# A change to a kernel

A Trainium2 kernel in raw Bass for eight cores. Each change is traced through the code before it is run; then its result is given, and at the end why.

## The inputs

From the reference program:

~~~python
D_MODEL = 1024
BATCH = 16
SEQ = 2048
DEPTH = 1
EPS = 1e-6
POOL_WINDOWS = (2, 4, 8, 16)
N_POOL_GROUPS = len(POOL_WINDOWS)
POOL_WIDTH = D_MODEL // 2
POOL_GC = POOL_WIDTH // N_POOL_GROUPS
HEAD_DIM = 64
N_Q_HEADS = (D_MODEL // 2) // HEAD_DIM
N_KV_HEADS = 2
GROUP = N_Q_HEADS // N_KV_HEADS
ATTN_WIDTH = N_Q_HEADS * HEAD_DIM
KV_WIDTH = N_KV_HEADS * HEAD_DIM
WINDOW = 128
BLOCK = 128
NEG_INF = -1e30
ROPE_THETA = 500000.0
ROT_DIM = HEAD_DIM // 4
N_BRANCHES = 2
GATE_WIDTH = N_BRANCHES * D_MODEL
IN_SPLITS = (POOL_WIDTH, POOL_WIDTH + ATTN_WIDTH, POOL_WIDTH + ATTN_WIDTH + KV_WIDTH,
             POOL_WIDTH + ATTN_WIDTH + 2 * KV_WIDTH)
IN_WIDTH = POOL_WIDTH + ATTN_WIDTH + 2 * KV_WIDTH + GATE_WIDTH
D_FF = 4 * D_MODEL
def setup_inputs(seed: int = 0) -> dict:
    key = jax.random.key(seed)
    ks = jax.random.split(key, 16)
    nrm = jax.random.normal
    f32 = jnp.float32
    def gain(k):
        return 1.0 + 0.1 * nrm(k, (DEPTH, D_MODEL), f32)
    return {
        "x": nrm(ks[0], (BATCH, SEQ, D_MODEL), f32),
        "g_mix_pre": gain(ks[1]),
        "w_in": nrm(ks[2], (DEPTH, D_MODEL, IN_WIDTH), f32) * D_MODEL ** -0.5,
        "b_in": 0.02 * nrm(ks[3], (DEPTH, IN_WIDTH), f32),
        "w_pool": nrm(ks[4], (DEPTH, N_POOL_GROUPS, POOL_GC, POOL_GC), f32) * POOL_GC ** -0.5,
        "pool_scale": 1.0 + 0.1 * nrm(ks[5], (DEPTH, POOL_WIDTH), f32),
        "attn_sinks": 0.5 * nrm(ks[6], (DEPTH, N_Q_HEADS), f32),
        "w_branch_pool": nrm(ks[7], (DEPTH, POOL_WIDTH, D_MODEL), f32) * POOL_WIDTH ** -0.5,
        "w_branch_attn": nrm(ks[8], (DEPTH, ATTN_WIDTH, D_MODEL), f32) * ATTN_WIDTH ** -0.5,
        "w_out": nrm(ks[9], (DEPTH, D_MODEL, D_MODEL), f32) * D_MODEL ** -0.5,
        "g_mix_post": gain(ks[10]),
        "g_mlp_pre": gain(ks[11]),
        "w_up": nrm(ks[12], (DEPTH, D_MODEL, D_FF), f32) * D_MODEL ** -0.5,
        "w_down": nrm(ks[13], (DEPTH, D_FF, D_MODEL), f32) * D_FF ** -0.5,
        "g_mlp_post": gain(ks[14]),
    }
~~~

## The kernel

This version passes the check below. Parts that the changes do not touch are left out, as marked.

~~~python
import contextlib
import numpy as np
import concourse.bass as bass
import concourse.mybir as mybir
from concourse.bass_utils import run_bass_kernel_spmd
F32 = mybir.dt.float32
BF16 = mybir.dt.bfloat16
I32 = mybir.dt.int32
AF = mybir.ActivationFunctionType
ALU = mybir.AluOpType
AX = mybir.AxisListType
NCORES = 8
# ... lines 13 to 16 left out
T = 512
NT = TOK_PER_CORE // T
LAST = NT - 1
EPS = 1e-6
ROPE_THETA = 500000.0
MAGIC = 12582912.0
# ... lines 23 to 30 stand in the diff
        self.known = known
        self.seen = {}
        self.value = {}
        self.sem = {}
    def inc(self, sem, *key, by=1):
        self.value[sem] = self.value.get(sem, 0) + by
        self.seen[(sem,) + key] = (sem, self.value[sem])
        return self.sem[sem], by
    def same(self, sem, *key, as_):
        self.seen[(sem,) + key] = self.seen[as_]
    def ge(self, sem, *key):
        name, value = self.known[(sem,) + key] if self.known is not None else ("c_dve", 1)
        return self.sem[name], value
def build_once(known):
    nc = bass.Bass("TRN2", target_bir_lowering=False, dynamic_dma_scratch_size=4096)
    es = contextlib.ExitStack()
    ev = Events(known)
    inc, same, ge = ev.inc, ev.same, ev.ge
# ... lines 49 to 52 left out
    w_u = din("w_u", [128, 8, 512])
    w_mix = din("w_mix", [8, 128, 3072])
    w_pool = din("w_pool", [128, 4, 128])
    w_out = din("w_out", [128, 8, 1024])
    w_up = din("w_up", [32, 128, 1024])
    w_down = din("w_down", [32, 128, 1024])
# ... lines 59 to 69 left out
    s_wup = scratch("s_wup", [32, 128, 1024], BF16)
    s_wdn = scratch("s_wdn", [32, 128, 1024], BF16)
# ... lines 72 to 83 left out
    def sb(name, shape, dt):
        t = at(name, shape, dt, place[0])
        place[0] = (end[0] + 31) // 32 * 32
        return t
    zone_up = place[0]
    wqkv = sb("wqkv", [128, 8, 768], BF16)
    wu = sb("wu", [128, 8, 512], BF16)
    xin = sb("xin", [128, 2, 1024], F32)
    htok = sb("htok", [128, 2, 1024], BF16)
    up = sb("up", [128, 4, 528], F32)
    ptmp = sb("ptmp", [128, 2, 528], F32)
# ... lines 95 to 101 stand in the diff
    vb = sb("vb", [128, 8, 128], BF16)
    place[0] = zone_up + 65536
    zone_mix = place[0]
    wmix = sb("wmix", [128, 8, 3072], BF16)
    zone_dn = zone_mix + 32768
    hT = sb("hT", [128, 3, 8, 512], BF16)
    wout = sb("wout", [128, 8, 1024], BF16)
# ... lines 109 to 131 left out
    maskp_i = sb("maskp_i", [128, 128], I32)
    maskc = sb("maskc", [128, 128], BF16)
    maskp = sb("maskp", [128, 128], BF16)
    wpool = sb("wpool", [128, 4, 128], BF16)
# ... lines 136 to 144 stand in the diff
    tmpc = sb("tmpc", [128, 16], F32)
    wup = at("wup", [128, 32, 8, 128], BF16, zone_up)
# ... lines 147 to 162 left out
    pa = es.enter_context(nc.psum_tensor("pa", [128, 1024], F32))
    pb = es.enter_context(nc.psum_tensor("pb", [128, 1024], F32))
    ps = es.enter_context(nc.psum_tensor("ps", [128, 2, 2, 256], F32))
    pt = es.enter_context(nc.psum_tensor("pt", [128, 512], F32))
    pv = es.enter_context(nc.psum_tensor("pv", [128, 512], F32))
    ps_bank = [ps[:, n, :, :].rearrange("p a b -> p (a b)") for n in range(2)]
# ... lines 169 to 171 left out
    pt16 = bank16(6)
    ps_alt = pa[:, :].rearrange("p (k g n) -> p k g n", k=2, g=2)
    tmpn = gt[:].rearrange("p a b n -> p a (b n)")
    diffs = (diff_even, diff_odd)
    wpoolf = gt[:, 0, 0, :].rearrange("p (g c) -> p g c", g=4)
# ... lines 177 to 183 stand in the diff
        ev.sem[name] = es.enter_context(nc.semaphore("d_" + name))
    PRE, POST, MLP, FF = range(4)
# ... lines 186 to 198 stand in the diff
        r0 = n * T + b * 128
        return slice(r0, r0 + 128)
    def x_buffer(n, b):
        return xres[:, b % 2, :] if n < 2 and b >= 2 else xin[:, b % 2, :]
    def x_loaded(n, b):
# ... lines 204 to 212 stand in the diff
        return 0 if t < LAST - 1 or (b + LAST - t) % 2 == 0 else 2
    def sync_program(sp):
        def const(out, in_, sem, key=""):
            with nc.allow_non_contiguous_dma(reason="small constant load"):
                sp.dma_start(out=out, in_=in_).then_inc(*inc(sem, key, by=16))
        def load_x(n, b):
# ... lines 219 to 222 left out
            sp.dma_start(out=x_buffer(n, b), in_=x_d[rows(n, b), :]).then_inc(*inc(x_loaded(n, b), n, b, by=16))
        def norm_out(n, b):
            sp.wait_ge(*ge("h", n, b))
            sp.dma_start(out=h_d[rows(n, b), :], in_=htok[:, b % 2, :]).then_inc(*inc("hst%d" % (b % 2), n, b, by=16))
            if n > 1 and n * 4 + b + 2 < NT * 4:
                load_x(*divmod(n * 4 + b + 2, 4))
        def norm_back(n, b):
            sp.wait_ge(*ge("hst%d" % (b % 2), n, b))
            if n >= 3 and b == 0:
                sp.wait_ge(*ge("ga_mm", n - 3, 7))
            s = n % 3
            sp.dma_start_transpose(out=hT[:, s, :, b * 128:(b + 1) * 128], in_=h_d[rows(n, b), :]).then_inc(
                *inc("ht%d" % (s * 4 + b), n, b, by=16))
        def load_res(t, b):
            if t > 0 or b >= 2:
                before = divmod(t * 4 + b - 2, 4)
                sp.wait_ge(*ge("xs%d" % (b % 2), *before))
                sp.wait_ge(*ge("h2", *before))
            else:
                sp.wait_ge(*ge("h", 1, 2 + b))
            sp.dma_start(out=xres[:, b % 2, :], in_=x_d[rows(t, b), :]).then_inc(*inc("rl%d" % (b % 2), t, b, by=16))
        def store_x1(t, b):
            sp.wait_ge(*ge("x1", t, b))
            sp.dma_start(out=x1_d[rows(t, b), :], in_=xres[:, b % 2, :]).then_inc(*inc("xs%d" % (b % 2), t, b, by=16))
        def store_h2(t, b):
# ... lines 248 to 258 stand in the diff
            for b in range(4):
                sp.wait_ge(*ge("hs%d" % (b % 2), t, b))
                sp.dma_start_transpose(out=h2T[:, t % 2, :, b * 128:(b + 1) * 128], in_=h2_d[rows(t, b), :]).then_inc(
                    *inc("h2t%d" % ((t % 2) * 4 + b), t, by=16))
# ... lines 263 to 270 left out
        const(sink8[:], attn_sinks.partition_broadcast(128), "c_small")
        for b in range(4):
            load_x(1, b)
        for b in range(4):
            norm_out(1, b)
# ... lines 276 to 279 left out
            norm_back(1, b)
        const(gpost[:], g_mix_post.partition_broadcast(128), "c_gains", "post")
        const(gpre2[:], g_mlp_pre.partition_broadcast(128), "c_gains")
        for t in range(-1, NT):
# ... lines 284 to 287 left out
            if t == LAST:
                sp.wait_ge(*ge("pv_mm", LAST, 7))
                sp.wait_ge(*ge("diff", LAST, 3))
# ... lines 291 to 294 left out
                load_h2T(0)
            if t >= 1:
# ... lines 297 to 302 stand in the diff
            if t >= 1:
                store_h2(t - 1, 3)
                load_res(t, 1)
            if t == LAST:
                sp.wait_ge(*ge("ba_mm", LAST, 7))
# ... lines 308 to 318 stand in the diff
                if 0 <= t < LAST and b >= 2:
                    store_h2(t, b - 2)
# ... lines 321 to 327 left out
        sp.wait_ge(*ge("mixn", LAST, 3))
        sp.dma_start(out=gpost2[:], in_=g_mlp_post.partition_broadcast(128)).then_inc(*inc("gpost2", by=16))
        def load_xb(t, b):
# ... lines 331 to 333 left out
            elif n < 2:
                sp.wait_ge(*ge("xs%d" % n, LAST, 2 + n))
                sp.wait_ge(*ge("h2", LAST, 2 + n))
# ... lines 337 to 341 left out
            sp.dma_start(out=xb[:, n % 3, :], in_=x1_d[rows(t, b), :]).then_inc(*inc("xb%d" % (n % 3), t, b, by=16))
        for n in range(3):
            load_xb(0, n)
        for t in range(NT):
# ... lines 346 to 349 left out
            for b in range(4):
                n = t * 4 + b
                sp.wait_ge(*ge("y", t, b))
                sp.dma_start(out=y_d[rows(t, b), :], in_=xb[:, n % 3, :]).then_inc(*inc("ys%d" % (n % 3), n, by=16))
# ... lines 354 to 357 left out
    def tensor_program(pe):
# ... lines 359 to 363 left out
        def qkv(n, b):
            take(2, "qkvp", n, b, 2)
            take(3, "qkvp", n, b, 2)
            pe.wait_ge(*(ge("hTc", n, b) if n == 0 else ge("ht%d" % (n % 3 * 4 + b), n, b)))
# ... lines 368 to 381 left out
        def qk_transposes(n, b):
            take(6, "qkev", n, b, 1)
            pe.wait_ge(*ge("rope", n, b, 3))
            pe.wait_ge(*ge("qkvp", n, b, 2))
# ... lines 386 to 388 left out
        def pool_in(n, c):
            take(in_bank(n, c), "u", n, c)
            if c == 0:
                for b in range(1, 4):
                    pe.wait_ge(*(ge("hTc", n, b) if n == 0 else ge("ht%d" % (n % 3 * 4 + b), n, b)))
                if n == 0:
                    pe.wait_ge(*ge("w_u"))
            for k in range(8):
                m = pe.matmul(bank[in_bank(n, c)], lhsT=wu[:, k, c * 128:(c + 1) * 128], rhs=hT[:, n % 3, k, :], start=k == 0, stop=k == 7)
            m.then_inc(*inc("u_mm", n, c))
        def fuse(fo):
            take(0, "fused", fo)
            if fo == 0:
                pe.wait_ge(*ge("c_dve", "wpool"))
            for g in range(4):
                m = pe.matmul(bank[0][:, g * 128:(g + 1) * 128], lhsT=wpool[:, g, :],
                              rhs=wmix[:, fo, 2048 + g * 128:2048 + (g + 1) * 128], start=True, stop=True)
            m.then_inc(*inc("fuse_mm", fo))
        def scores(a, hs):
            tb, h = divmod(hs, 2)
            gb = block(a, hs)
# ... lines 410 to 426 stand in the diff
        def prob_transposes(a, hs):
            take(6, "ptm", a, hs, 1)
            pe.wait_ge(*ge("pn", a, hs))
            for j in range(4):
                m = pe.transpose(pt16[:, j, :], pn[:, j, :], ident[:])
            m.then_inc(*inc("pt_mm", a, hs))
        def values(a, hs):
            h = hs % 2
            gb = block(a, hs)
            take(7, "yat", a, hs)
            pe.wait_ge(*ge("ptm", a, hs, 1))
            parts = ([(ptp, (gb - 1) % 8)] if gb > 0 else []) + [(ptc, gb % 8)]
            for n, (probs, ks) in enumerate(parts):
                for kv in range(2):
                    r0 = kv * 64
                    m = pe.matmul(pv[r0:r0 + 64, h * 256:(h + 1) * 256], lhsT=vb[:, ks, r0:r0 + 64],
                                  rhs=probs[:, 2 * kv:2 * kv + 2, :].rearrange("p j q -> p (j q)"),
                                  start=n == 0, stop=n == len(parts) - 1, tile_position=(0, r0))
                    if n == len(parts) - 1:
                        m.then_inc(*inc("pv_mm", a, hs) if kv == 1 else inc("pv_mm", a, hs, 0))
        def gate(t, fo, i):
            name = ("gp", "ga")[i]
            take(2 + i, name, t, fo)
            if t == 0 and i == 0:
                pe.wait_ge(*ge("w_mix%d" % fo))
            for k in range(8):
                c0 = (k * 2 + i) * 128
                m = pe.matmul(bank[2 + i], lhsT=wmix[:, fo, c0:c0 + 128], rhs=hT[:, t % 3, k, :], start=k == 0, stop=k == 7)
            m.then_inc(*inc(name + "_mm", t, fo))
        def branch(t, fo, i):
            name = ("bp_mm", "ba_mm")[i]
            take(i, "t12", t, fo, i)
            if fo == 0 and i == 0:
                pe.wait_ge(*ge("diff", t, 3))
            if t == 0 and i == 0:
                pe.wait_ge(*ge("fused", fo))
            if fo == 0 and i == 1:
                pe.wait_ge(*ge("yat", t, 7))
            for c in range(4):
                c0 = 2048 + (i * 4 + c) * 128
# ... lines 467 to 469 left out
        def mix_out(t, b):
# ... lines 471 to 474 left out
            if t == 0 and b == 0:
                pe.wait_ge(*ge("w_out"))
# ... lines 477 to 483 left out
        pe.wait_ge(*ge("c_dve", "ident"))
# ... lines 485 to 530 left out
        for t in range(NT):
            for b in range(4):
                pe.wait_ge(*ge("h2t%d" % ((t % 2) * 4 + b), t))
            for j in range(32):
# ... lines 535 to 537 left out
                if t == 0 and j % 4 == 0:
                    pe.wait_ge(*ge("wl%d" % (j // 4)))
# ... lines 540 to 542 left out
            for b in range(4):
# ... lines 544 to 547 left out
                for j in range(32):
                    if b == 0:
                        pe.wait_ge(*ge("act", t, j))
                    if t == 0 and b == 0 and j % 4 == 0:
                        pe.wait_ge(*ge("wl%d" % (8 + j // 4)))
# ... lines 553 to 556 left out
    def scalar_program(sc):
        def pre_square(n, b):
            sc.wait_ge(*ge(x_loaded(n, b), n, b))
            if n > 0 or b >= 2:
                before = divmod(n * 4 + b - 2, 4)
                sc.wait_ge(*(ge("h_tr", *before) if before[0] < 1 else ge("hst%d" % (b % 2), *before)))
            sc.activation(out=htok[:, b % 2, :], in_=x_buffer(n, b), func=AF.Square, scale=1.0 / 32.0,
                          accum_out=stat(PRE, n, b, 0)).then_inc(*inc("presq", n, b))
        def copy_hT(n, b):
            sc.wait_ge(*ge("h_tr", n, b))
            sc.copy(out=hT[:, n, :, b * 128:(b + 1) * 128], in_=bank16(4 + b)).then_inc(*inc("hTc", n, b))
        def pool_in(n, c):
            sc.wait_ge(*ge("u_mm", n, c))
            if n > 0:
                sc.wait_ge(*ge("diff", n - 1, c))
                sc.wait_ge(*ge("halo", n - 1))
            sc.activation(out=up[:, c, 16:528], in_=bank[in_bank(n, c)], func=AF.Identity, bias=bug[:, c:c + 1]).then_inc(*inc("u", n, c))
        def qk_evict(n, b):
            gb = (n % 4) * 4 + b
            sc.wait_ge(*ge("qk_tr", n, b))
# ... lines 577 to 583 stand in the diff
            if fo >= 2:
                sc.wait_ge(*ge("merged", t, fo - 2))
            elif t > 0:
                sc.wait_ge(*ge("x1", t - 1, 2 + fo))
            sc.activation(out=gt[:, fo % 2, i, :], in_=bank[2 + i], func=AF.Tanh, scale=0.5,
                          bias=bug[:, 4 + i * 8 + fo:5 + i * 8 + fo]).then_inc(*inc(name, t, fo))
        def exps(a, hs):
            sc.wait_ge(*ge("nm", a, hs))
# ... lines 592 to 601 stand in the diff
            if a >= 2 and hs == 0:
                sc.wait_ge(*ge("ba_mm", a - 2, 7))
            sc.copy(out=yattn[:, a % 2, 2 * h:2 * h + 2, tb * 128:(tb + 1) * 128],
                    in_=pv[:, h * 256:(h + 1) * 256].rearrange("p (g q) -> p g q", g=2)).then_inc(*inc("yat", a, hs))
        def fuse(fo):
            sc.wait_ge(*ge("fuse_mm", fo))
            sc.copy(out=wmix[:, fo, 2048:2560], in_=bank[0]).then_inc(*inc("fused", fo))
        def post_square(t, b):
            sc.wait_ge(*ge("wo_mm", t, b))
            if b >= 2:
                sc.wait_ge(*ge("x1", t, b - 2))
            two = pa if wo_pair(t, b) == 0 else pb
            sc.activation(out=tmpn[:, b % 2, :], in_=two[:, :], func=AF.Square, scale=1.0 / 32.0,
                          accum_out=stat(POST, t, b, 0)).then_inc(*inc("postsq", t, b))
        def x1_square(t, b):
            sc.wait_ge(*ge("x1", t, b))
            if t > 0 or b >= 2:
                sc.wait_ge(*ge("hs%d" % (b % 2), *divmod(t * 4 + b - 2, 4)))
            sc.activation(out=h2b[:, b % 2, :], in_=xres[:, b % 2, :], func=AF.Square, scale=1.0 / 32.0,
                          accum_out=stat(MLP, t, b, 0)).then_inc(*inc("x1sq", t, b))
        for name, tab in (("sint", sint), ("cost", cost)):
            sc.wait_ge(*ge("c_dve", name))
            sc.activation(out=tab[:], in_=angt, func=AF.Sin).then_inc(*inc("c_act", name))
        for b in range(4):
            pre_square(0, b)
# ... lines 627 to 629 left out
        sc.wait_ge(*ge("c_dve", "consts"))
        for b in range(1, 4):
            qk_evict(0, b - 1)
        pre_square(1, 0)
        pre_square(1, 1)
        for t in range(-1, NT):
            a, n = t + 1, t + 2
            for fo in range(8):
# ... lines 638 to 641 left out
                if a < NT and fo >= 2:
                    values(a, fo - 2)
                if 0 < a < NT and fo == 0:
# ... lines 645 to 650 stand in the diff
                    fuse(fo)
                if a < NT:
# ... lines 653 to 663 left out
            for b in range(4):
                if 0 <= t < LAST and b > 0:
                    post_square(t, b - 1)
# ... lines 667 to 673 stand in the diff
                    values(a, 7)
                if 0 <= t < LAST and b > 0:
                    x1_square(t, b - 1)
        for t in range(NT):
            for j in range(32):
# ... lines 679 to 687 left out
                sc.activation(out=rl[:, (t * 32 + j) % 3, :], in_=bank[4 + j % 4], func=AF.Relu).then_inc(*inc("relu", t, j))
            for b in range(4):
# ... lines 690 to 692 left out
                else:
                    sc.wait_ge(*ge("x1", LAST, 2 + b))
                two = pa if b % 2 == 0 else pb
                sc.activation(out=tmp2[:, b % 2, :], in_=two[:, :], func=AF.Square, scale=1.0 / 32.0,
                              accum_out=stat(FF, t, b, 0)).then_inc(*inc("ffsq", t, b))
    def vector_program(ve):
        step = [0]
        def after(m):
            step[0] += 1
            m.then_inc(*inc("c_dve", step[0]))
            ve.wait_ge(*ge("c_dve", step[0]))
            return ("c_dve", step[0])
        def norm(n, b):
            ve.wait_ge(*ge("rs", PRE, n, b))
            if n == 0 and b == 0:
                ve.wait_ge(*ge("c_gpre", ""))
            ve.scalar_tensor_tensor(out=htok[:, b % 2, :], in0=x_buffer(n, b), scalar=stat(PRE, n, b, 2), in1=gpre[:],
                                    op0=ALU.mult, op1=ALU.mult).then_inc(*inc("h", n, b))
        def qkv(n, b):
            gb = (n % 4) * 4 + b
# ... lines 713 to 717 left out
            ve.tensor_tensor(out=vb[:, gb % 8, :], in0=pb[:, 640:768], in1=bqkv[:, 640:768], op=ALU.add).then_inc(*inc("qkvp", n, b, 0))
# ... lines 719 to 723 left out
            bias = bqkv[:, 0:640].rearrange("p (h d) -> p h d", h=10)
            ve.tensor_tensor(out=qkrot[:, b % 2, :, :], in0=heads[:, :, 0:16], in1=bias[:, :, 0:16],
                             op=ALU.add).then_inc(*inc("qkvp", n, b, 1))
# ... lines 727 to 747 stand in the diff
                ve.wait_ge(*ge("pv_mm", *divmod(a * 8 + hs - 1, 8)))
            ve.tensor_tensor(out=ptp[:], in0=pt16[:, 0:4, :], in1=maskp[:].unsqueeze(1).broadcast_to([128, 4, 128]),
                             op=ALU.mult).then_inc(*inc("ptm", a, hs, 0))
            ve.tensor_tensor(out=ptc[:], in0=pt16[:, 0:4, :], in1=maskc[:].unsqueeze(1).broadcast_to([128, 4, 128]),
# ... lines 752 to 761 stand in the diff
                ve.wait_ge(*ge(mm, t, fo))
                g = gt[:, fo % 2, i, :]
                ve.scalar_tensor_tensor(out=g, in0=g, scalar=1.0, in1=bank[i], op0=ALU.add, op1=ALU.mult).then_inc(*inc("t12", t, fo, i))
        def post_gain(t, b):
            two = pa if wo_pair(t, b) == 0 else pb
            ve.wait_ge(*ge("postsq", t, b))
            if t == 0 and b == 0:
                ve.wait_ge(*ge("c_gains", ""))
            ve.tensor_tensor(out=tmpn[:, b % 2, :], in0=two[:, :], in1=gpost[:], op=ALU.mult).then_inc(*inc("mixn", t, b))
        def residual(t, b):
            ve.wait_ge(*ge("rs", POST, t, b))
            ve.wait_ge(*ge("mixn", t, b))
            ve.wait_ge(*ge("rl%d" % (b % 2), t, b))
            ve.scalar_tensor_tensor(out=xres[:, b % 2, :], in0=tmpn[:, b % 2, :], scalar=stat(POST, t, b, 2), in1=xres[:, b % 2, :],
                                    op0=ALU.mult, op1=ALU.add).then_inc(*inc("x1", t, b))
        def mlp_norm(t, b):
            ve.wait_ge(*ge("rs", MLP, t, b))
            ve.scalar_tensor_tensor(out=h2b[:, b % 2, :], in0=xres[:, b % 2, :], scalar=stat(MLP, t, b, 2), in1=gpre2[:],
                                    op0=ALU.mult, op1=ALU.mult).then_inc(*inc("h2", t, b))
        def pool_diff(a, gi):
            w = 2 ** (gi + 1)
            cur = ptmp[:, WIN_LAST[gi], :]
            ve.wait_ge(*ge("win", a, gi, gi))
            diffT = diffs[a % 2]
            if a > 1:
                ve.wait_ge(*ge("bp_mm", a - 2, 7))
            m = ve.scalar_tensor_tensor(out=diffT[:, gi, :], in0=cur[:, 16:528], scalar=1.0 / w, in1=up[:, gi, 16:528],
                                        op0=ALU.mult, op1=ALU.subtract)
            if a % 4 != 0:
                m.then_inc(*inc("diff", a, gi))
                return
            m.then_inc(*inc("win_d", a, gi, 0))
            ve.tensor_tensor(out=tmpc[:, 0:15], in0=cur[:, 16:31], in1=invc[:, gi, 0:15], op=ALU.mult).then_inc(*inc("win_d", a, gi, 1))
            ve.wait_ge(*ge("win_d", a, gi, 1))
            ve.tensor_tensor(out=diffT[:, gi, 0:15], in0=tmpc[:, 0:15], in1=up[:, gi, 16:31], op=ALU.subtract).then_inc(*inc("diff", a, gi))
            ve.wait_ge(*ge("diff", a, gi))
        after(ve.memset(negs[:], NEG))
        ve.wait_ge(*ge("c_pool", "ident"))
        same("c_dve", "ident", as_=after(ve.tensor_copy(out=ident[:], in_=identf)))
        ve.wait_ge(*ge("c_pool", "pos"))
        after(ve.tensor_copy(out=posf, in_=posi))
# ... lines 803 to 805 left out
        c1 = 6.28125
        c2 = float(2.0 * np.pi - 6.28125)
        for name, shift in (("sint", 0.0), ("cost", float(np.pi / 2))):
            if name == "cost":
                ve.wait_ge(*ge("c_act", "sint"))
            after(ve.tensor_scalar(out=angt, in0=ang, scalar1=shift, scalar2=None, op0=ALU.add))
            after(ve.tensor_scalar(out=angk, in0=angt, scalar1=float(1.0 / (2.0 * np.pi)), scalar2=MAGIC, op0=ALU.mult, op1=ALU.add))
            after(ve.tensor_scalar(out=angk, in0=angk, scalar1=-MAGIC, scalar2=None, op0=ALU.add))
            after(ve.scalar_tensor_tensor(out=angt, in0=angk, scalar=-c1, in1=angt, op0=ALU.mult, op1=ALU.add))
            after(ve.scalar_tensor_tensor(out=angt, in0=angk, scalar=-c2, in1=angt, op0=ALU.mult, op1=ALU.add))
            same("c_dve", name, as_=after(ve.tensor_scalar(out=angt, in0=angt, scalar1=3.1415925, scalar2=-3.1415925,
                                                           op0=ALU.min, op1=ALU.max)))
        for b in range(4):
            norm(0, b)
        ve.wait_ge(*ge("c_pool", "mask"))
        after(ve.tensor_copy(out=maskp_i[:], in_=maskf[:, 0, :]))
        after(ve.tensor_copy(out=maskp[:], in_=maskf[:, 1, :]))
        after(ve.tensor_scalar(out=maskc[:], in0=maskp[:], scalar1=-1.0, scalar2=1.0, op0=ALU.mult, op1=ALU.add))
        after(ve.tensor_scalar(out=nsin[:], in0=sint[:], scalar1=-1.0, scalar2=None, op0=ALU.mult))
        ve.wait_ge(*ge("c_pool", "inv"))
        for gi in range(4):
            after(ve.tensor_copy(out=invc[:, gi, :], in_=invi))
        for gi in range(4):
            after(ve.tensor_scalar(out=invc[:, gi, :], in0=invc[:, gi, :], scalar1=float(2 ** (gi + 1)), scalar2=None, op0=ALU.min))
        after(ve.reciprocal(out=invc[:], in_=invc[:]))
# ... lines 831 to 837 stand in the diff
        norm(1, 0)
        norm(1, 1)
        for t in range(-1, NT):
            a, n = t + 1, t + 2
            for fo in range(8):
                if t >= 0 and fo > 0:
                    merge(t, fo - 1)
                if a < NT:
# ... lines 846 to 873 stand in the diff
                if n < NT and t >= 0:
                    qkv(n, b)
# ... lines 876 to 881 left out
        for t in range(NT):
            for j in range(32):
# ... lines 884 to 888 left out
                ve.wait_ge(*ge("relu", t, j))
# ... lines 890 to 892 left out
                ve.tensor_tensor(out=act[:, j, :], in0=r, in1=r, op=ALU.mult).then_inc(*inc("act", t, j))
            for b in range(4):
# ... lines 895 to 898 left out
                ve.scalar_tensor_tensor(out=tmp2[:, b % 2, :], in0=two[:, :], scalar=stat(FF, t, b, 2), in1=gpost2[:],
                                        op0=ALU.mult, op1=ALU.mult).then_inc(*inc("ffn", t, b))
# ... lines 901 to 908 stand in the diff
            po.tensor_scalar(out=stat(kind, t, b, 1), in0=stat(kind, t, b, 0), scalar1=eps, scalar2=None,
                             op0=ALU.add).then_inc(*inc("rs", kind, t, b, "sum"))
            po.wait_ge(*ge("rs", kind, t, b, "sum"))
            po.tensor_tensor(out=stat(kind, t, b, 2), in0=stat(kind, t, b, 1), in1=mhalf[:], op=ALU.pow).then_inc(*inc("rs", kind, t, b))
        def rope(n, b):
            gb = (n % 4) * 4 + b
            q = b % 2
            rot, ra, rb = qkrot[:, q, :, :], ropea[:, q, :, :], ropeb[:, q, :, :]
            po.wait_ge(*ge("qkvp", n, b, 1))
            po.tensor_tensor(out=ra.rearrange("p h (two d) -> p (h two) d", two=2), in0=rot.rearrange("p h (two d) -> p (h two) d", two=2),
                             in1=cost[:, gb, :].unsqueeze(1).broadcast_to([128, 20, 8]), op=ALU.mult).then_inc(*inc("rope", n, b, 0))
            po.tensor_tensor(out=rb[:, :, 0:8], in0=rot[:, :, 8:16], in1=nsin[:, gb, :].unsqueeze(1).broadcast_to([128, 10, 8]),
                             op=ALU.mult).then_inc(*inc("rope", n, b, 1))
            po.tensor_tensor(out=rb[:, :, 8:16], in0=rot[:, :, 0:8], in1=sint[:, gb, :].unsqueeze(1).broadcast_to([128, 10, 8]),
                             op=ALU.mult).then_inc(*inc("rope", n, b, 2))
# ... lines 924 to 926 left out
            po.tensor_tensor(out=qkb[:, q, :].rearrange("p (h d) -> p h d", h=10)[:, :, 0:16], in0=ra, in1=rb,
                             op=ALU.add).then_inc(*inc("rope", n, b, 3))
        def window(a, gi, st):
            src = up[:, gi, :] if st == 0 else ptmp[:, (WIN_FIRST[gi] + st - 1) % 2, :]
            dst = ptmp[:, (WIN_FIRST[gi] + st) % 2, :]
            sh = 2 ** st
            lo = 2 * sh - 1
            if st == 0:
                po.wait_ge(*ge("u", a, gi))
                if gi == 0:
                    po.wait_ge(*(ge("halo", a - 1) if a > 0 else ge("halo", "zero")))
                    if a > 0:
                        po.wait_ge(*ge("diff", a - 1, 3))
            else:
                po.wait_ge(*ge("win", a, gi, st - 1))
            if gi > 0 and st <= 1:
                po.wait_ge(*ge("diff", a, gi - 1))
            po.tensor_tensor(out=dst[:, lo:528], in0=src[:, lo:528], in1=src[:, lo - sh:528 - sh], op=ALU.add).then_inc(
                *inc("win", a, gi, st))
        def halo(a):
            for gi in range(4):
                po.wait_ge(*ge("diff", a, gi))
# ... lines 949 to 951 left out
                po.memset(up[:, :, 0:16], 0.0).then_inc(*inc("halo", a))
        def prob_norm(a, hs):
# ... lines 954 to 971 stand in the diff
        po.wait_ge(*ge("c_pool", "onem"))
        po.affine_select(out=identf, in_=identf, pattern=[[-1, 128]], compare_op=ALU.is_equal, fill=0.0, base=0,
                         channel_multiplier=1).then_inc(*inc("c_pool", "ident"))
        po.affine_select(out=maskf[:, 0, :], in_=maskf[:, 0, :], pattern=[[1, 128]], compare_op=ALU.is_gt, fill=0.0, base=0,
                         channel_multiplier=-1).then_inc(*inc("c_pool", "mask0"))
        po.affine_select(out=maskf[:, 1, :], in_=maskf[:, 1, :], pattern=[[-1, 128]], compare_op=ALU.is_gt, fill=0.0, base=0,
                         channel_multiplier=1).then_inc(*inc("c_pool", "mask"))
        po.iota(posi, pattern=[[128, 16]], base=0, channel_multiplier=1).then_inc(*inc("c_pool", "pos"))
        po.iota(invi, pattern=[[1, 16]], base=1, channel_multiplier=0).then_inc(*inc("c_pool", "inv"))
# ... lines 981 to 993 stand in the diff
            rope(0, b)
        root(PRE, 1, 0, "presq", EPS)
        root(PRE, 1, 1, "presq", EPS)
        for t in range(-1, NT):
            a, n = t + 1, t + 2
            for fo in range(8):
                if fo == 0 and t > 0:
# ... lines 1001 to 1017 stand in the diff
                merge(t, 7)
            if a < LAST:
                halo(a)
            for b in range(4):
                if t >= 0 and b > 0:
# ... lines 1023 to 1029 stand in the diff
        root(POST, LAST, 3, "postsq", 4.0 * EPS)
        root(MLP, LAST, 3, "x1sq", EPS)
        for t in range(NT):
            for b in range(4):
                root(FF, t, b, "ffsq", EPS)
                po.wait_ge(*ge("ffn", t, b))
                n = t * 4 + b
                po.wait_ge(*ge("xb%d" % (n % 3), t, b))
                po.tensor_tensor(out=xb[:, n % 3, :], in0=xb[:, n % 3, :], in1=tmp2[:, b % 2, :], op=ALU.add).then_inc(*inc("y", t, b))
# ... lines 1039 to 1043 left out
    es.close()
# ... lines 1045 to 1049 left out
def kernel(x, g_mix_pre, w_in, b_in, w_pool, pool_scale, attn_sinks, w_branch_pool, w_branch_attn, w_out,
           g_mix_post, g_mlp_pre, w_up, w_down, g_mlp_post):
# ... lines 1052 to 1088 left out
~~~

## The check

Each version is built for the chip and then run in the instruction-level simulator with its race detector on. The run must end, and the outputs must be finite and agree with the reference within bounds. A version can fail by a data race, a semaphore race, a deadlock, NaN or inf, wrong values, a read of memory that it has not written, or a refusal by the build. The simulator fills memory that was never written with NaN and refuses most reads of bytes that still belong to an earlier tile.

## Change 1, to the kernel above

~~~diff
--- before.py
+++ after.py
@@ -23,8 +23,8 @@
 NEG = -1e30
 ENGINE_EVENTS = (
     "qkv_mm", "u_mm", "gp_mm", "ga_mm", "bp_mm", "ba_mm", "s_mm", "pt_mm", "pv_mm", "qk_tr", "fuse_mm", "wo_mm", "up_mm", "dn_mm", "h_tr",
-    "presq", "hTc", "u", "qkev", "gp", "ga", "ex", "es", "yat", "fused", "postsq", "x1sq", "relu", "ffsq", "c_act",
-    "h", "qkvp", "cp", "mx", "nm", "nms", "ptm", "den", "rec", "t12", "mixn", "x1", "h2", "diff", "win_d", "act", "ffn", "c_dve",
+    "presq", "hTc", "u", "qkev", "gp", "ga", "ex", "yat", "fused", "postsq", "x1sq", "relu", "ffsq", "c_act",
+    "h", "qkvp", "cp", "sk", "mx", "nm", "ptm", "rec", "t12", "mixn", "x1", "h2", "diff", "win_d", "act", "ffn", "c_dve",
     "rs", "win", "halo", "pn", "merged", "rope", "y", "c_pool")
 class Events:
     def __init__(self, known):
@@ -95,7 +95,7 @@
     diff_even = sb("diff_even", [128, 4, 512], BF16)
     qT = sb("qT", [128, 4, 4, 128], BF16)
     kT = sb("kT", [128, 16 * 128], BF16)
-    prob = sb("prob", [128, 4, 128], F32)
+    prob = sb("prob", [128, 4, 132], F32)
     pn = sb("pn", [128, 4, 128], BF16)
     ptc = sb("ptc", [128, 4, 128], BF16)
     ptp = sb("ptp", [128, 4, 128], BF16)
@@ -136,9 +136,8 @@
     bug = sb("bug", [128, 20], F32)
     pscale = sb("pscale", [128, 4], F32)
     sink8 = sb("sink8", [128, 8], F32)
-    nsink8 = sb("nsink8", [128, 8], F32)
     stats = sb("stats", [128, 128], F32)
-    att = sb("att", [128, 2, 7, 4], F32)
+    att = sb("att", [128, 2, 4, 4], F32)
     invc = sb("invc", [128, 4, 16], F32)
     negs = sb("negs", [128, 1], F32)
     mhalf = sb("mhalf", [128, 1], F32)
@@ -177,7 +176,7 @@
     for name in ENGINE_EVENTS:
         ev.sem[name] = es.enter_context(nc.semaphore(name))
     dma_events = ["c_gpre", "c_qkv", "c_small", "c_gains", "w_qkv", "w_u", "w_out", "gpost2"]
-    dma_events += ["w_mix%d" % f for f in range(8)] + ["cast%d" % c for c in range(16)] + ["wl%d" % c for c in range(16)]
+    dma_events += ["w_mix%d" % f for f in range(8)] + ["cast%d" % c for c in range(32)] + ["wl%d" % c for c in range(16)]
     dma_events += ["xl0", "xl1", "xl2", "xl3", "hst0", "hst1", "rl0", "rl1", "xs0", "xs1", "hs0", "hs1", "xb0", "xb1", "xb2", "ys0", "ys1", "ys2"]
     dma_events += ["ht%d" % n for n in range(12)] + ["h2t%d" % n for n in range(8)]
     for name in dma_events:
@@ -186,13 +185,11 @@
     def stat(kind, t, b, n):
         c = ((kind * 2 + t % 2) * 4 + b) * 4 + n
         return stats[:, c:c + 1]
-    MX, NM, NMS, SUM, ES, DEN, REC = range(7)
+    MX, NM, SUM, REC = range(4)
     def small(hs, n):
         return att[:, hs % 2, n, :]
     def of_half(t8, h):
         return t8.rearrange("p (kv h g) -> p h kv g", kv=2, h=2)[:, h, :, :]
-    def four(ap):
-        return ap.rearrange("p (kv g) -> p kv g", kv=2)
     def block(a, hs):
         return (a % 4) * 4 + hs // 2
     def rows(n, b):
@@ -204,9 +201,12 @@
         return "xl%d" % (b if n < 2 else b % 2)
     def score_bank(a, hs):
         return 0 if a == 0 and hs % 2 == 1 else 4
-    def score_parts(a, hs):
-        s = ps_alt if score_bank(a, hs) == 0 else ps
-        return [s[:, :, :, c:c + 128].rearrange("p a b n -> p (a b) n") for c in (0, 128)]
+    def scores_of(a, hs):
+        return ps_alt if score_bank(a, hs) == 0 else ps
+    def score_part(a, hs, c0, c1):
+        return scores_of(a, hs)[:, :, :, c0:c1].rearrange("p a b n -> p (a b) n")
+    def key_columns(gb):
+        return slice((15 - gb) * 128, (16 - gb) * 128)
     def in_bank(n, c):
         return c % 2 if n == 0 else 4 + c % 2
     def wo_pair(t, b):
@@ -248,11 +248,13 @@
             sp.wait_ge(*ge("h2", t, b))
             sp.dma_start(out=h2_d[rows(t, b), :], in_=h2b[:, b % 2, :]).then_inc(*inc("hs%d" % (b % 2), t, b, by=16))
         def load_up(c):
-            sp.wait_ge(*ge("cast%d" % c))
+            for half in range(2):
+                sp.wait_ge(*ge("cast%d" % (2 * c + half)))
             sp.dma_start(out=wup[:, 4 * c:4 * c + 4, :, :].rearrange("p j k n -> p j (k n)"),
                          in_=s_wup[4 * c:4 * c + 4].rearrange("j p n -> p j n")).then_inc(*inc("wl%d" % c, by=16))
         def load_dn(c):
-            sp.wait_ge(*ge("cast%d" % (8 + c)))
+            for half in range(2):
+                sp.wait_ge(*ge("cast%d" % (16 + 2 * c + half)))
             sp.dma_start(out=wdn[:, 4 * c:4 * c + 4, :],
                          in_=s_wdn[4 * c:4 * c + 4].rearrange("j p n -> p j n")).then_inc(*inc("wl%d" % (8 + c), by=16))
         def load_h2T(t):
@@ -297,6 +299,10 @@
                 store_x1(t - 1, 3)
                 store_h2(t - 1, 2)
                 load_res(t, 0)
+            if t == 0:
+                for b in range(3):
+                    norm_out(2, b)
+                    norm_back(2, b)
             if 0 <= t and t + 2 < NT:
                 norm_out(t + 2, 3)
                 norm_back(t + 2, 3)
@@ -308,11 +314,11 @@
                 for c in range(5):
                     load_dn(c)
             for b in range(1, 4):
-                if t + 3 < NT:
+                if 0 <= t and t + 3 < NT:
                     norm_out(t + 3, b - 1)
                 if t >= 0:
                     store_x1(t, b - 1)
-                if t + 3 < NT:
+                if 0 <= t and t + 3 < NT:
                     norm_back(t + 3, b - 1)
                 if t == LAST:
                     store_h2(t, b - 1)
@@ -410,17 +416,17 @@
             f = score_bank(a, hs)
             take(f, "ex", a, hs, 3)
             take(f + 1, "ex", a, hs, 3)
-            s = ps_alt if f == 0 else ps
+            s = scores_of(a, hs)
             pe.wait_ge(*ge("qkev", a, tb, 1))
             for g2 in range(2):
                 for kv in range(2):
                     r0 = kv * 64
                     lhsT = qT[r0:r0 + 64, tb, 2 * h + g2, :]
                     if gb > 0:
-                        m = pe.matmul(s[:, kv, g2, :], lhsT=lhsT, rhs=kT[r0:r0 + 64, (gb - 1) * 128:(gb + 1) * 128],
+                        m = pe.matmul(s[:, kv, g2, :], lhsT=lhsT, rhs=kT[r0:r0 + 64, (15 - gb) * 128:(17 - gb) * 128],
                                       start=True, stop=True, tile_position=(r0, 0))
                     else:
-                        m = pe.matmul(s[:, kv, g2, 128:256], lhsT=lhsT, rhs=kT[r0:r0 + 64, 0:128],
+                        m = pe.matmul(s[:, kv, g2, 0:128], lhsT=lhsT, rhs=kT[r0:r0 + 64, key_columns(0)],
                                       start=True, stop=True, tile_position=(r0, 0))
                     if g2 == 1:
                         m.then_inc(*inc("s_mm", a, hs, kv))
@@ -577,7 +583,7 @@
             if n > 0:
                 sc.wait_ge(*ge("s_mm", n - 1, 2 * b + 1, 1))
             sc.copy(out=qT[:, b, :, :], in_=pt16[:, 0:4, :]).then_inc(*inc("qkev", n, b, 0))
-            sc.copy(out=kT[:, gb * 128:(gb + 1) * 128], in_=pt16[:, 4, :]).then_inc(*inc("qkev", n, b, 1))
+            sc.copy(out=kT[:, key_columns(gb)], in_=pt16[:, 4, :]).then_inc(*inc("qkev", n, b, 1))
         def gate(t, fo, i):
             name = ("gp", "ga")[i]
             sc.wait_ge(*ge(name + "_mm", t, fo))
@@ -592,10 +598,8 @@
             if a > 0 or hs > 0:
                 sc.wait_ge(*ge("pn", *divmod(a * 8 + hs - 1, 8)))
             for j in range(4):
-                sc.activation(out=prob[:, j, :], in_=score_parts(a, hs)[1][:, j, :], func=AF.Exp, scale=0.125, bias=small(hs, NM)[:, j:j + 1],
-                              accum_out=small(hs, SUM)[:, j:j + 1]).then_inc(*inc("ex", a, hs, j))
-            sc.wait_ge(*ge("nms", a, hs))
-            sc.activation(out=small(hs, ES), in_=small(hs, NMS), func=AF.Exp).then_inc(*inc("es", a, hs))
+                sc.activation(out=prob[:, j, 0:129], in_=score_part(a, hs, 0, 129)[:, j, :], func=AF.Exp, scale=0.125,
+                              bias=small(hs, NM)[:, j:j + 1], accum_out=small(hs, SUM)[:, j:j + 1]).then_inc(*inc("ex", a, hs, j))
         def values(a, hs):
             tb, h = divmod(hs, 2)
             sc.wait_ge(*ge("pv_mm", a, hs))
@@ -645,6 +649,8 @@
                     qk_evict(a, 3)
                 if t < 0 and fo in EARLY_NORMS:
                     pre_square(*EARLY_NORMS[fo])
+                if t == 0 and fo in SQUARES_2:
+                    pre_square(2, SQUARES_2[fo])
                 if t >= 0:
                     gate(t, fo, 0)
                 if t == 0:
@@ -667,7 +673,7 @@
                 if n < NT:
                     if t >= 0 and b > 0:
                         qk_evict(n, b - 1)
-                    if t < NT - 3 and (t >= 0 or b >= 2):
+                    if 0 <= t < NT - 3:
                         pre_square(t + 3, b)
                     pool_in(n, b)
                 if a < NT and b == 0:
@@ -727,21 +733,18 @@
             ve.tensor_tensor(out=qkb[:, b % 2, :].rearrange("p (h d) -> p h d", h=10)[:, :, 16:64], in0=heads[:, :, 16:64],
                              in1=bias[:, :, 16:64], op=ALU.add).then_inc(*inc("qkvp", n, b, 2))
         def score_max(a, hs):
-            h = hs % 2
             ve.wait_ge(*ge("s_mm", a, hs, 0))
             ve.wait_ge(*ge("s_mm", a, hs, 1))
-            mask = maskp_i[:].unsqueeze(1).broadcast_to([128, 4, 128])
-            s_prev, s_cur = score_parts(a, hs)
-            data = s_prev if block(a, hs) > 0 else negs[:].unsqueeze(1).broadcast_to([128, 4, 128])
-            ve.copy_predicated(out=s_cur, mask=mask, data=data).then_inc(*inc("cp", a, hs))
+            ve.tensor_scalar(out=scores_of(a, hs)[:, :, :, 128:129].rearrange("p a b n -> p a (b n)"), in0=of_half(sink8[:], hs % 2),
+                             scalar1=8.0, scalar2=None, op0=ALU.mult).then_inc(*inc("sk", a, hs))
+            mask = maskp_i[:, 1:128].unsqueeze(1).broadcast_to([128, 4, 127])
+            data = score_part(a, hs, 129, 256) if block(a, hs) > 0 else negs[:].unsqueeze(1).broadcast_to([128, 4, 127])
+            ve.copy_predicated(out=score_part(a, hs, 1, 128), mask=mask, data=data).then_inc(*inc("cp", a, hs))
             ve.wait_ge(*ge("cp", a, hs))
-            ve.tensor_reduce(out=small(hs, MX), in_=s_cur, axis=AX.X, op=ALU.max).then_inc(*inc("mx", a, hs))
+            ve.wait_ge(*ge("sk", a, hs))
+            ve.tensor_reduce(out=small(hs, MX), in_=score_part(a, hs, 0, 129), axis=AX.X, op=ALU.max).then_inc(*inc("mx", a, hs))
             ve.wait_ge(*ge("mx", a, hs))
-            ve.scalar_tensor_tensor(out=four(small(hs, NM)), in0=four(small(hs, MX)), scalar=-0.125, in1=of_half(nsink8[:], h),
-                                    op0=ALU.mult, op1=ALU.min).then_inc(*inc("nm", a, hs))
-            ve.wait_ge(*ge("nm", a, hs))
-            ve.tensor_tensor(out=four(small(hs, NMS)), in0=four(small(hs, NM)), in1=of_half(sink8[:], h),
-                             op=ALU.add).then_inc(*inc("nms", a, hs))
+            ve.tensor_scalar(out=small(hs, NM), in0=small(hs, MX), scalar1=-0.125, scalar2=None, op0=ALU.mult).then_inc(*inc("nm", a, hs))
         def prob_parts(a, hs):
             ve.wait_ge(*ge("pt_mm", a, hs))
             if a > 0 or hs > 0:
@@ -752,10 +755,7 @@
                              op=ALU.mult).then_inc(*inc("ptm", a, hs, 1))
         def denominators(a, hs):
             ve.wait_ge(*ge("ex", a, hs, 3))
-            ve.wait_ge(*ge("es", a, hs))
-            ve.tensor_tensor(out=small(hs, DEN), in0=small(hs, SUM), in1=small(hs, ES), op=ALU.add).then_inc(*inc("den", a, hs))
-            ve.wait_ge(*ge("den", a, hs))
-            ve.reciprocal(out=small(hs, REC), in_=small(hs, DEN)).then_inc(*inc("rec", a, hs))
+            ve.reciprocal(out=small(hs, REC), in_=small(hs, SUM)).then_inc(*inc("rec", a, hs))
         def merge(t, fo):
             for i, (gate, mm) in enumerate((("gp", "bp_mm"), ("ga", "ba_mm"))):
                 ve.wait_ge(*ge(gate, t, fo))
@@ -831,7 +831,6 @@
         ve.wait_ge(*ge("c_small", ""))
         same("c_dve", "wpool", as_=after(ve.tensor_tensor(out=wpool[:], in0=wpoolf, in1=pscale[:].unsqueeze(2).broadcast_to([128, 4, 128]),
                                                           op=ALU.mult)))
-        after(ve.tensor_scalar(out=nsink8[:], in0=sink8[:], scalar1=-1.0, scalar2=None, op0=ALU.mult))
         same("c_dve", "consts", as_=after(ve.tensor_scalar(out=bug[:, 4:20], in0=bug[:, 4:20], scalar1=0.5, scalar2=None, op0=ALU.mult)))
         for b in range(4):
             qkv(0, b)
@@ -846,28 +845,32 @@
                     score_max(a, fo)
                 if fo == 0 and t > 0:
                     post_gain(t - 1, 3)
-                if t < 0 and fo % 2 == 0:
+                if t < 0 and fo % 2 == QKV_1_IN:
                     qkv(1, fo // 2)
+                if t < 0 and fo in EARLY_NORMS:
+                    norm(*EARLY_NORMS[fo])
+                if t < 0 and fo in FIRST_DIFF_AT:
+                    pool_diff(a, FIRST_DIFF_AT[fo])
                 if a < NT and fo > 0:
                     prob_parts(a, fo - 1)
                 if a < NT:
                     denominators(a, fo)
                 if fo == 0 and t > 0:
                     residual(t - 1, 3)
-                if a < NT and fo in DIFF_AT:
+                if 0 < a < NT and fo in DIFF_AT:
                     pool_diff(a, DIFF_AT[fo])
-                if t < 0 and fo in EARLY_NORMS:
-                    norm(*EARLY_NORMS[fo])
                 if fo == 2 and t > 0:
                     mlp_norm(t - 1, 2)
-                if fo == 4 and 0 <= t and t + 2 < NT:
+                if t == 0 and fo in NORMS_2:
+                    norm(2, NORMS_2[fo])
+                if fo == 4 and 0 < t and t + 2 < NT:
                     norm(t + 2, 3)
                 if fo == 5 and t > 0:
                     mlp_norm(t - 1, 3)
             if t >= 0:
                 merge(t, 7)
             for b in range(4):
-                if t < NT - 3 and (t >= 0 and b >= 1 or b == 3):
+                if 0 <= t < NT - 3 and b >= 1:
                     norm(t + 3, b - 1)
                 if 0 <= t < LAST and b > 0:
                     post_gain(t, b - 1)
@@ -901,8 +904,12 @@
     WIN_FIRST = (0, 1, 1, 0)
     WIN_LAST = (0, 0, 1, 1)
     WIN_AT = {0: ((0, 0),), 1: ((1, 0), (1, 1)), 2: ((2, 0), (2, 1)), 3: ((2, 2),), 4: ((3, 0), (3, 1)), 5: ((3, 2),), 6: ((3, 3),)}
-    EARLY_NORMS = {0: (1, 2), 2: (1, 3), 5: (2, 0), 7: (2, 1)}
+    EARLY_NORMS = {0: (1, 2), 2: (1, 3)}
     DIFF_AT = {0: 0, 1: 1, 3: 2, 6: 3}
+    QKV_1_IN = 0
+    FIRST_DIFF_AT = {1: 0, 2: 1, 4: 2, 7: 3}
+    SQUARES_2 = {0: 0, 1: 1, 3: 2, 4: 3}
+    NORMS_2 = {1: 0, 2: 1, 4: 2, 5: 3}
     def pool_program(po):
         def root(kind, t, b, sq, eps):
             po.wait_ge(*ge(sq, t, b))
@@ -954,18 +961,21 @@
             po.wait_ge(*ge("rec", a, hs))
             if a > 0 or hs > 0:
                 po.wait_ge(*ge("pt_mm", *divmod(a * 8 + hs - 1, 8)))
-            po.tensor_tensor(out=pn[:], in0=prob[:], in1=small(hs, REC).unsqueeze(2).broadcast_to([128, 4, 128]),
+            po.tensor_tensor(out=pn[:], in0=prob[:, :, 0:128], in1=small(hs, REC).unsqueeze(2).broadcast_to([128, 4, 128]),
                              op=ALU.mult).then_inc(*inc("pn", a, hs))
         def merge(t, fo):
             po.wait_ge(*ge("t12", t, fo, 1))
             if t > 0 and fo == 0:
                 po.wait_ge(*ge("wo_mm", t - 1, 3))
             po.tensor_tensor(out=merged[:, fo, :], in0=gt[:, fo % 2, 0, :], in1=gt[:, fo % 2, 1, :], op=ALU.add).then_inc(*inc("merged", t, fo))
+        def cast_mix(f):
+            po.dma_start(out=wmix[:, f, :], in_=w_mix[f]).then_inc(*inc("w_mix%d" % f, by=16))
         def cast_mlp(c):
-            src, dst = (w_up, s_wup) if c < 8 else (w_down, s_wdn)
-            c0 = (c % 8) * 4
-            po.dma_start(out=dst[c0:c0 + 4], in_=src[c0:c0 + 4]).then_inc(*inc("cast%d" % c, by=16))
+            src, dst = (w_up, s_wup) if c < 16 else (w_down, s_wdn)
+            c0 = (c % 16) * 2
+            po.dma_start(out=dst[c0:c0 + 2], in_=src[c0:c0 + 2]).then_inc(*inc("cast%d" % c, by=16))
         po.dma_start(out=wqkv[:], in_=w_qkv).then_inc(*inc("w_qkv", by=16))
+        po.dma_start(out=wu[:], in_=w_u).then_inc(*inc("w_u", by=16))
         po.memset(mhalf[:], -0.5).then_inc(*inc("c_pool", "mhalf"))
         po.memset(identf, 1.0).then_inc(*inc("c_pool", "one"))
         po.memset(maskf, 1.0).then_inc(*inc("c_pool", "onem"))
@@ -981,13 +991,6 @@
         po.memset(up[:, :, 0:16], 0.0).then_inc(*inc("halo", "zero"))
         for b in range(4):
             root(PRE, 0, b, "presq", EPS)
-            if b == 2:
-                po.dma_start(out=wu[:], in_=w_u).then_inc(*inc("w_u", by=16))
-        for f in range(4):
-            po.dma_start(out=wmix[:, f, :], in_=w_mix[f]).then_inc(*inc("w_mix%d" % f, by=16))
-        for f in range(4, 8):
-            po.dma_start(out=wmix[:, f, :], in_=w_mix[f]).then_inc(*inc("w_mix%d" % f, by=16))
-        po.dma_start(out=wout[:], in_=w_out).then_inc(*inc("w_out", by=16))
         po.wait_ge(*ge("c_dve", "consts"))
         po.wait_ge(*ge("c_act", "cost"))
         for b in range(4):
@@ -1001,17 +1004,28 @@
                     root(POST, t - 1, 3, "postsq", 4.0 * EPS)
                 if t >= 0 and fo > 0:
                     merge(t, fo - 1)
-                if a < NT:
+                if 0 < a < NT:
                     for gi, st in WIN_AT.get(fo, ()):
                         window(a, gi, st)
                 if t < 0 and fo in EARLY_NORMS:
                     root(PRE, *EARLY_NORMS[fo], "presq", EPS)
-                if t < 0 and fo % 2 == 0:
+                if t == 0 and fo in SQUARES_2:
+                    root(PRE, 2, SQUARES_2[fo], "presq", EPS)
+                if t < 0 and fo % 2 == QKV_1_IN:
                     rope(1, fo // 2)
                 if a < NT:
                     prob_norm(a, fo)
-                if 0 <= t < 4 and 2 <= fo < 6:
-                    cast_mlp(4 * t + fo - 2)
+                if t < 0:
+                    for gi, st in WIN_AT.get(fo, ()):
+                        window(a, gi, st)
+                if t < 0 and fo % 2 == 0:
+                    cast_mix(fo // 2)
+                if t == 0 and fo < 4:
+                    cast_mix(4 + fo)
+                if t == 0 and fo == 5:
+                    po.dma_start(out=wout[:], in_=w_out).then_inc(*inc("w_out", by=16))
+                if 1 <= t and 1 <= fo < 7 and 6 * (t - 1) + fo - 1 < 32:
+                    cast_mlp(6 * (t - 1) + fo - 1)
                 if fo == 1 and t > 0:
                     root(MLP, t - 1, 3, "x1sq", EPS)
             if t >= 0:
@@ -1023,7 +1037,7 @@
                     root(POST, t, b - 1, "postsq", 4.0 * EPS)
                 if n < NT and t >= 0:
                     rope(n, b)
-                if t < NT - 3 and (t >= 0 or b >= 2):
+                if 0 <= t < NT - 3:
                     root(PRE, t + 3, b, "presq", EPS)
                 if t >= 0 and b > 0:
                     root(MLP, t, b - 1, "x1sq", EPS)
~~~

### Trace

1. The hunks in order.
- Events: `es`, `nms`, `den` go and `sk` comes. `cast` grows from 16 to 32 semaphores.
- `prob` rows go from 128 to 132 floats; `nsink8` goes; `att` drops to 4 planes.
- Helpers: `score_part`, and `key_columns`, which reverses `kT` block order.
- `load_up`/`load_dn` wait on two casts each.
- Sync: n=2 norms move from t=-1 to t=0.
- PE: scores read reversed `kT`; current keys land in columns 0:128, previous in 128:256.
- Scalar: `kT` eviction, 129-wide exps, `SQUARES_2`.
- Vector: sink in column 128, 127-wide copy, direct reciprocal, new order of norms and diffs.
- Pool: `w_u` moved up to right after `w_qkv`, windows after `prob_norm` at t<0, `cast_mix` spread out, casts in pairs.

2. Space and semaphores. Lines 95 to 101 are exactly seven buffers, so the zone before `place[0] = zone_up + 65536` can be added up: 12288+8192+8192+4096+8448+4224 = 45440. Then `diff_even`, `qT`, `kT` add 12288 (57728), `prob` 4\*132\*4 = 2112 (59840), `pn`/`ptc`/`ptp` 3072 (62912), `vb` 2048: 64960, under 65536. Engine names are 15+14+17+8 = 54 and DMA names 8+56+18+20 = 102: 156 in all.

3. Do the reversed keys pair correctly? For gb=5, `(15 - gb) * 128:(17 - gb) * 128` is 1280:1536. `key_columns(5)` is 1280:1408 (current) and `key_columns(4)` is 1408:1536 (previous). For gb=15 the range is 0:256; for gb=1 it is 1792:2048, inside 2048. gb=0 writes score columns 0:128 from 1920:2048. Each block still has one slot, reused only four tiles later, as before the reversal.

4. Does the sink destroy a needed score? Column 128 holds previous key 0. `maskf[:, 0, :]` is kept where column minus partition is above 0, so mask column 0 is never set. The copy therefore loses nothing by starting at column 1: `maskp_i[:, 1:128]` pairs destination 1..127 with source 129..255, so key j meets key j. With gb=0 the source is `negs`, and the unwritten 129..255 are not read.

5. Softmax algebra. `sk` stores 8\*sink, the reduction runs over 0:129, and NM is -0.125\*max. The exp of column 128 is exp(sink + NM), so SUM is the old SUM plus ES. `of_half(sink8[:], hs % 2)` is [128,2,2] over kv and g, matching the score planes' kv and g2. `pn` reads only `prob[:, :, 0:128]`.

6. Operand legality. The sink write is VectorE, SBUF in and fp32 PSUM out. The Trainium skill's PSUM page asks for 4-byte write dtypes and at most one PSUM tensor input; `copy_predicated` has mask in SBUF and data in PSUM or SBUF, as written. The `(b n)` grouping has n=1, a singleton; how the builder merges it is not shown, so no fault rests on it. 129 floats at g2\*256 stay within a 512-float bank.

7. Ordering in the score chain. `sk` and `cp` both follow waits on `s_mm` for both kv, hence after PE's writes to both banks. They touch 128 and 1..127/129..255, disjoint. The reduction waits on `cp` and `sk`, NM on `mx`, exps on `nm`. PE's next scores take the banks after `ex` 3. The skill warns that VectorE queue order does not make a same-engine read safe; each such read here has its wait. `sink8` is covered by `ge("c_small", "")` before the first score.

8. Removed waits: `es`, `nms`, `den`, and VectorE's own on `nm`. Each guarded a read no longer made. The reciprocal still waits for `ex` 3. SUM for hs is rewritten only after `pn(hs-1)`, which implies the reciprocal of hs-1, whose own waits place the older reads before it. NM of slot hs%2 is rewritten after `s_mm(hs)`, which needs at least `ex(hs-2)`.

9. t=-1, could the new vector order block? fo=0: `norm(1,2)` needs pool `root(1,2)`, which stands before `prob_norm(0,0)`, so no rec is required. Then `denominators(0,0)`, `prob_norm(0,0)`, window (0,0). fo=1: `pool_diff(0,0)` takes that window; its diff frees window (1,0). fo=2: `norm(1,3)` needs `root(1,3)`, before `prob_norm(0,2)`; diff 1 uses windows from pool fo=1. fo=4: diff 2 uses window (2,2) from pool fo=3. fo=7: diff 3 uses (3,3) from fo=6. Window (3,0) at pool fo=4 waits diff 2, already reached. No cycle.

10. t=0, n=2. Scalar squares at fo 0,1,3,4; pool roots at the same fo; vector norms at 1,2,4,5. `pre_square(2,2)` at fo=3 waits `hst0(2,0)`, stored by sync after vector fo=1. Its x load follows the same `norm_out(2,0)`. `norm_out(2,3)` comes from the existing line. Then `pre_square(3,0)` waits `hst0(2,2)`, issued before sync's b loop. `norm(t+2,3)` now needs `0 < t`, so n=3..7 remain and n=2 is not repeated. The last trip, t=5, gives n=7.

11. Weights. `cast_mix` 0..3 go out at t=-1 fo 0,2,4,6 and 4..7 at t=0 fo 0..3. PE's gate waits on each `w_mix`. Pool fo=3 needs only merges up to 2, so issuing `w_mix7` there does not depend on gate 7. `w_out` at fo=5 precedes `mix_out(0,0)`, whose wait is printed.

12. Casts. 6\*(t-1)+fo-1 runs 0..5 at t=1, 24..29 at t=5, and 30,31 at t=6: each once. `load_up(c)` needs rows 4c..4c+3, which are casts 2c and 2c+1; `load_dn` uses 16+2c likewise. Each cast has its own semaphore, as the skill's DMA page advises for transfers in flight, and casting DMAs issue from GpSimd as it requires.

13. Is the earlier `w_u` load safe? It no longer follows `root(PRE,0,2)`. `wu` is its own allocation; printed later overlays such as `wup` belong to the MLP. Whether a setup scratch (`angt`, `posi`) lies there is in left-out lines, so this stays open without counting as a fault.

14. Weighing. No printed line gives a race, cycle or wrong value. The riskiest new access is the sink write into column 128 of live scores: closed by the two `s_mm` waits before it, `ge("sk", a, hs)` after it, and a mask that never selects that key. The residue is the early `w_u` and the singleton merge. The forecast is a pass.

Verdict before the run: it passes the check (chance of passing: 77 in 100).

### Result

The version passed the check. It also gave the right result on a Trainium2 chip.

## Why change 1 passed

A near version failed with a data race:

~~~text
RaceCondition: Single-core race (core 0)
READ(ps) without proper synchronization with prior op WRITE(ps) which is DVE instruction #76, but this READ is only synchronized with DVE instructions through #74.
Prior Instruction I-12872 : DVE TensorScalarPtr out=[dt.float32@ps_set+128:[[1024, 128], [256, 4]]] in=[dt.float32@sink8_84_set:[[8, 128], [4, 2], [1, 2]], 8] op0=AluOpType.mult reverse0=False op1=AluOpType.bypass reverse1=False apply_transpose=False is_tensor_scalar_addr=False is_scalar_tensor_tensor=False is_tensor_tensor_scan=False negate_second_output=False  update:S[sk]++1
[cut]
~~~

From that version to this one:

~~~diff
--- before.py
+++ after.py
@@ -738,7 +738,7 @@
             ve.tensor_scalar(out=scores_of(a, hs)[:, :, :, 128:129].rearrange("p a b n -> p a (b n)"), in0=of_half(sink8[:], hs % 2),
                              scalar1=8.0, scalar2=None, op0=ALU.mult).then_inc(*inc("sk", a, hs))
-            mask = maskp_i[:].unsqueeze(1).broadcast_to([128, 4, 128])
-            data = score_part(a, hs, 128, 256) if block(a, hs) > 0 else negs[:].unsqueeze(1).broadcast_to([128, 4, 128])
-            ve.copy_predicated(out=score_part(a, hs, 0, 128), mask=mask, data=data).then_inc(*inc("cp", a, hs))
+            mask = maskp_i[:, 1:128].unsqueeze(1).broadcast_to([128, 4, 127])
+            data = score_part(a, hs, 129, 256) if block(a, hs) > 0 else negs[:].unsqueeze(1).broadcast_to([128, 4, 127])
+            ve.copy_predicated(out=score_part(a, hs, 1, 128), mask=mask, data=data).then_inc(*inc("cp", a, hs))
             ve.wait_ge(*ge("cp", a, hs))
             ve.wait_ge(*ge("sk", a, hs))
~~~

The place most likely to break was the sink write into column 128 of the score planes, issued just before `copy_predicated` on VectorE with no wait between them. The near version read `score_part(a, hs, 128, 256)`, so its data included column 128. Its message names that write (`TensorScalarPtr`, `ps_set+128`, step 256, count 4, `S[sk]++1`) as DVE #76 and reports a READ(ps) synchronized only through #74. The reader's line is cut; it is the copy, since the differing lines change only that instruction and the race went away with them.

Here the copy reads `score_part(a, hs, 129, 256)` and writes columns 1 to 127, so it shares no bytes with the sink write. `tensor_reduce` does read column 128, but only after `ve.wait_ge(*ge("sk", a, hs))`. Dropping column 0 of the copy changes no value: `affine_select` keeps column minus partition above 0, so mask column 0 is always 0.

The deciding rule is the VectorE skill page's: without a semaphore between two consecutive VectorE instructions, a same-engine read after write is not safe. The message applies that rule. No chip run of the near version is shown.

The trace in hindsight. Step 7 decided it: "128 and 1..127/129..255, disjoint", with step 4 showing that the narrowing loses no key.

Step 14 is false in "closed by the two `s_mm` waits before it, `ge("sk", a, hs)` after it, and a mask": the near version has all of these (its unsliced mask is 0 in the same column), yet it raced. The start at 129 closes it.

Step 11 is false in "needs only merges up to 2": before `cast_mix(7)` Pool also passes `root(PRE, 2, 2, ...)`, `prob_norm(1, 3)` and window (1, 2, 2).

Step 8 rested on the left-out body of `take`, step 13 on left-out overlays. The pass settles the early `w_u` load for this version. The message shows the sink write's free dims, `(b n)` among them, merged as [256, 4].

To carry over. When a VectorE write is placed into PSUM columns beside an existing VectorE read, compare the exact column ranges, masked-off elements included: a mask that never selects a column does not stop the race detector from counting it as read.
